# A change to a kernel

A Trainium2 kernel in Tile. Each change is traced through the code before it is run; then its result is given, and at the end why.

## The inputs

From the reference program:

~~~python
D_MODEL = 1024
BATCH = 1
SEQ = 1024
DEPTH = 1
DEC_BATCH = 8
DEC_SEQ = 1
PAST_LEN = 8192
PAGE_SIZE = 128
N_META = 16
D_MIX = D_MODEL
HG_WIDTH = D_MIX // 2
HG_HEAD_DIM = 128
HG_HEADS = HG_WIDTH // HG_HEAD_DIM
HG_CHUNK = 64
SSM_WIDTH = D_MIX - HG_WIDTH
SSM_HEAD_DIM = 64
SSM_HEADS = SSM_WIDTH // SSM_HEAD_DIM
SSM_GROUPS = 2
SSM_STATE = 128
SSM_CHUNK = 128
CONV_WIDTH = 4
CONV_DIM = SSM_WIDTH + 2 * SSM_GROUPS * SSM_STATE
D_FF = 2816
D_IN_PROJ = 4 * HG_WIDTH + SSM_WIDTH + CONV_DIM + SSM_HEADS
SPLITS = (HG_WIDTH, 2 * HG_WIDTH, 3 * HG_WIDTH, 4 * HG_WIDTH,
          4 * HG_WIDTH + SSM_WIDTH, 4 * HG_WIDTH + SSM_WIDTH + CONV_DIM)
EPS = 1e-6
kernel_name = 'hymba_hgrn2_mamba2_macaron_step'
_drawn_inputs = setup_inputs
def setup_inputs(seed: int = 0) -> dict:
    key = jax.random.key(seed)
    ks = jax.random.split(key, 32)
    f32 = jnp.float32
    def nrm(k, shape, scale):
        return scale * jax.random.normal(k, shape, f32)
    L = DEPTH
    dt0 = jnp.exp(jax.random.uniform(ks[20], (L, SSM_HEADS), f32, math.log(1e-3), math.log(1e-1)))
    return {
        'x_prompt': nrm(ks[0], (BATCH, SEQ, D_MODEL), 1.0),
        'x_sample': nrm(ks[1], (DEC_BATCH, DEC_SEQ, D_MODEL), 1.0),
        'state_hgrn': nrm(ks[2], (L, DEC_BATCH, HG_HEADS, HG_HEAD_DIM, HG_HEAD_DIM), 0.3),
        'state_ssm': nrm(ks[3], (L, DEC_BATCH, SSM_HEADS, SSM_HEAD_DIM, SSM_STATE), 0.1),
        'state_conv': nrm(ks[4], (L, DEC_BATCH, CONV_WIDTH - 1, CONV_DIM), 1.0),
        'meta_tokens': nrm(ks[5], (N_META, D_MODEL), 1.0),
        'lb_logits': nrm(ks[6], (L + 1, HG_WIDTH), 0.5),
        'norm_ffn1': 1.0 + nrm(ks[7], (L, D_MODEL), 0.02),
        'w_ffn1_gate': nrm(ks[8], (L, D_MODEL, D_FF), D_MODEL ** -0.5),
        'w_ffn1_up': nrm(ks[9], (L, D_MODEL, D_FF), D_MODEL ** -0.5),
        'w_ffn1_down': nrm(ks[10], (L, D_FF, D_MODEL), D_FF ** -0.5),
        'norm_mix': 1.0 + nrm(ks[11], (L, D_MODEL), 0.02),
        'w_in': nrm(ks[12], (L, D_MODEL, D_IN_PROJ), D_MODEL ** -0.5),
        'hg_norm': 1.0 + nrm(ks[13], (L, HG_WIDTH), 0.02),
        'conv_w': nrm(ks[14], (L, CONV_WIDTH, CONV_DIM), CONV_WIDTH ** -0.5),
        'conv_b': nrm(ks[15], (L, CONV_DIM), 0.01),
        'dt_bias': dt0 + jnp.log(-jnp.expm1(-dt0)),
        'a_log': jnp.log(jax.random.uniform(ks[21], (L, SSM_HEADS), f32, 1.0, 16.0)),
        'd_skip': 1.0 + nrm(ks[16], (L, SSM_HEADS), 0.1),
        'ssm_norm': 1.0 + nrm(ks[17], (L, SSM_WIDTH), 0.02),
        'w_out': nrm(ks[18], (L, D_MIX, D_MODEL), D_MIX ** -0.5),
        'norm_ffn2': 1.0 + nrm(ks[19], (L, D_MODEL), 0.02),
        'w_ffn2_gate': nrm(ks[22], (L, D_MODEL, D_FF), D_MODEL ** -0.5),
        'w_ffn2_up': nrm(ks[23], (L, D_MODEL, D_FF), D_MODEL ** -0.5),
        'w_ffn2_down': nrm(ks[24], (L, D_FF, D_MODEL), D_FF ** -0.5),
        'norm_final': 1.0 + nrm(ks[25], (D_MODEL,), 0.02),
    }
def setup_inputs(seed=0):
    import zlib
    import numpy as np
    out = dict(_drawn_inputs(seed))
    spreads = {}
    factors = {'norm_ffn1': 4.262,
     'hg_norm': 8.0,
     'conv_b': 4.043,
     'ssm_norm': 5.452,
     'norm_ffn2': 8.0,
     'norm_final': 2.804}
    for name, (base, spread) in spreads.items():
        noise = np.random.default_rng([zlib.crc32(name.encode()), seed]).standard_normal(out[name].shape)
        drawn = base * np.exp(spread * noise) if base else spread * noise
        out[name] = __import__('jax').numpy.asarray(drawn.astype(out[name].dtype))
    for name, factor in factors.items():
        out[name] = (out[name] * factor).astype(out[name].dtype)
    return out
~~~

## The kernel

This version passes the check below. Parts that the changes do not touch are left out, as marked.

~~~python
import math
from contextlib import ExitStack
import concourse.bass as bass
import concourse.tile as tile
from concourse import mybir
from concourse.masks import make_identity
from concourse._compat import with_exitstack
F32 = mybir.dt.float32
F32R = mybir.dt.float32r
U8 = mybir.dt.uint8
AF = mybir.ActivationFunctionType
ALU = mybir.AluOpType
PSUM = bass.MemoryType.PSUM
DRAM = bass.MemoryType.DRAM
P = 128
D = 1024
KT = D // P
NM = 16
SEQ = 1024
TP = NM + SEQ
NS = 8
T = TP + NS
DFF = 2816
EPS = 1e-6
Q = T // 4
CHUNKS = [(0, 350), (350, 350), (700, 348)]
TO = T - NM
CHUNKS_O = [(NM, 344), (NM + 344, 344), (NM + 688, 344)]
# ... lines 29 to 35 stand in the diff
C_Q, C_F, C_I, C_G, C_Z, C_X, C_DT = 0, 512, 1024, 1536, 2048, 2560, 3584
class Pack:
    def __init__(self, K, tag="s"):
        self.K = K
        self.tag = tag
        self.left = 0
    def tile(self, shape, dt=F32):
        n = 1
        for s in shape[1:]:
            n *= s
        if n > self.left:
            self.cur = self.K.slot(self.tag)
            self.left = SW
        t = self.cur[: shape[0], SW - self.left : SW - self.left + n]
        self.left -= n
        if len(shape) == 3:
            t = t.rearrange("p (a b) -> p a b", a=shape[1])
        elif len(shape) == 4:
            t = t.rearrange("p (a b c) -> p a b c", a=shape[1], b=shape[2])
        return t
class Core:
    def __init__(self, ctx, tc):
        self.nc = tc.nc
        self.tc = tc
        ent = ctx.enter_context
        self.const = ent(tc.tile_pool(name="const", bufs=1))
        self.wsp = ent(tc.tile_pool(name="wsp", bufs=6))
        self.tmp = ent(tc.tile_pool(name="tmp", bufs=2))
        self.sml = ent(tc.tile_pool(name="sml", bufs=2))
        self.mis = ent(tc.tile_pool(name="mis", bufs=4, space=PSUM))
        self.dram = ent(tc.tile_pool(name="dr", bufs=1, space=DRAM))
        self.big = ent(tc.tile_pool(name="big", bufs=1))
        self.n = 0
        self.junk = None
        self.tokens(T)
        self.banks_ = ent(ExitStack())
        self.banks(1)
    def tokens(self, n):
        self.T, self.Q = n, n // 4
    def banks(self, n):
        self.banks_.close()
        self.acc = self.banks_.enter_context(self.tc.tile_pool(name="acc", bufs=4 if n == 1 else 1, space=PSUM))
        self.pairs = n == 2
        self.turn = 0
    def keep_clock(self, n):
        if self.junk is None:
            c = self.ws()[:, :256]
            self.nc.vector.tensor_copy(c.rearrange("p (a b) -> p a b", a=2), self.ones[1][:, None, :].broadcast_to([P, 2, P]))
            self.junk = c, self.psum()[:, :256]
        c, ps = self.junk
        for _ in range(n):
            self.nc.tensor.matmul(ps, c[:, :P], c, start=True, stop=True)
    def uid(self, s):
        self.n += 1
        return f"{s}_{self.n}"
    def slot(self, tag, w=SW, dt=F32):
        t = self.big.tile([P, SW], dt, tag=tag, name=self.uid(tag), bufs=SLOTS[tag])
        return t[:, :w]
    def t(self, w=CW):
        t = self.tmp.tile([P, 2 * Q], F32, tag="t", name=self.uid("t"), bufs=9)
        return t[:, :w]
    def raw(self, w=512):
        t = self.tmp.tile([P, 512], F32, tag="r", name=self.uid("r"), bufs=8)
        return t[:, :w]
    def psum2(self, i=None):
        assert self.pairs
        if i is None:
            i, self.turn = self.turn, 1 - self.turn
        else:
            self.turn = 1 - i
        return self.acc.tile([P, 2, 512], F32, tag=f"acc{i}", name=self.uid("acc"))
    def psum(self):
        assert not self.pairs
        return self.acc.tile([P, 512], F32, tag="acc", name=self.uid("acc"))
    def psm(self):
        return self.mis.tile([P, 512], F32, tag="mis", name=self.uid("mis"))
    def pack(self, tag="s"):
        return Pack(self, tag)
    def ws(self, dt=F32R):
        return self.wsp.tile([P, 1024], dt, tag="ws", name=self.uid("ws"))
# ... lines 116 to 123 left out
    def split_w(self, raw, t=None):
        t = self.ws() if t is None else t
# ... lines 126 to 136 left out
    def rstd(self, out, ps, w, after=None):
        nc = self.nc
        if after is not None:
# ... lines 140 to 154 left out
        self.K, self.v, self.scale = K, v, scale
        self.w = v.shape[1] // 4
    def root(self):
        K, w = self.K, self.w
# ... lines 159 to 175 left out
        K, w = self.K, self.w
# ... lines 177 to 180 left out
    def __init__(self, K, h, spread=None):
        self.K, self.h, self.spread = K, h, spread
# ... lines 183 to 190 left out
        K = self.K
# ... lines 192 to 200 left out
        K = self.K
# ... lines 202 to 212 left out
        K = self.K
# ... lines 214 to 228 left out
class Spread:
    def __init__(self, K):
        self.K = K
        self.t = None
    def tile(self):
        if self.t is None:
# ... lines 235 to 241 left out
    K.xhi, K.xlo = ([K.slot("u", T, F32R) for k in range(KT)] for i in range(2))
# ... lines 243 to 254 left out
class Blocks:
    def __init__(self, K, half):
        self.K, self.half = K, half
# ... lines 258 to 268 left out
    def sum_(self, p):
        x, y = {5: (7, 1), 6: (3, 5), 7: (3, 7), 4: (2, 6)}[p]
        x, y = self.b[x], self.b[y]
        t = self.b[p] if p == 7 else self.new(p)
        self.K.nc.vector.tensor_sub(t, x, y)
# ... lines 274 to 284 left out
def proj(K, wh, wl, evac, chunks=CHUNKS):
# ... lines 286 to 294 left out
class Fill:
    def __init__(self, K, units):
        self.K = K
        self.units = units
        self.done = set()
        self.jobs, self.period, self.n = [], 1, 0
        self.steps = self.run()
    def run(self):
        K = self.K
# ... lines 304 to 306 left out
        for i, (name, _, begin, seq) in enumerate(self.units):
# ... lines 308 to 319 left out
    def __call__(self, n):
        for _ in range(n):
            next(self.steps, None)
            self.n += 1
            if self.jobs and self.n % self.period == 0:
                self.jobs.pop(0)()
# ... lines 326 to 328 left out
class Steps:
    def __init__(self):
        self.steps = []
        self.at = {}
    def before(self, i, fn):
        self.at.setdefault(max(i, 0), []).append(fn)
    def add(self, mm, post=None):
# ... lines 336 to 339 left out
    def run(self):
        for i, (mm, post) in enumerate(self.steps):
            for fn in self.at.pop(i, ()):
# ... lines 343 to 346 left out
        for i in sorted(self.at):
            for fn in self.at[i]:
                fn()
class Left:
    def __init__(self, K, srcs, n, apart=()):
        self.K, self.n, self.apart = K, n, apart
        self.srcs = dict(zip((1, 7, 4, 2), srcs))
# ... lines 354 to 357 left out
    def sum_(self, p):
        x, y, op = {5: (7, 4, ALU.add), 6: (5, 1, ALU.subtract), 7: (1, 7, ALU.subtract), 3: (2, 6, ALU.subtract)}[p]
        if p not in self.raw:
            self.raw[p] = (self.K.t if p in self.apart else self.K.raw)(self.n * P)
        self.K.nc.vector.tensor_tensor(self.raw[p], self.raw[x], self.raw[y], op)
# ... lines 363 to 371 left out
    def plan(self, S, s0, late, sums):
        for ps, ds, fn in (
            ((1, 7, 4, 2), (-11, -11, -10, -10), self.load),
            (ORDER, [2 * i - 4 + late for i in range(7)], self.hi),
            (ORDER, [2 * i - 3 + late for i in range(7)], self.lo),
            ((5, 6, 7, 3), [d + sums for d in (-7, -7, -6, -5)], self.sum_),
        ):
            for p, d in zip(ps, ds):
                S.before(s0 + d, lambda p=p, fn=fn: fn(p))
    def plan_apart(self, S, s0, uses):
        for p, d in ((7, -10), (4, -9), (1, -9), (2, -7)):
            S.before(s0 + d, lambda p=p: self.load(p))
        for p, d in ((5, -5), (6, -4), (7, -3), (3, -2)):
            S.before(s0 + d, lambda p=p: self.sum_(p))
        for p, d in uses.items():
            S.before(s0 + d - 4, lambda p=p: self.hi(p))
            S.before(s0 + d - 3, lambda p=p: self.lo(p))
def product(K, ps, w, op, n, first, last, more=False):
# ... lines 390 to 395 left out
        self.K, self.w, self.ops, self.n, self.post = K, w, ops, n, post
# ... lines 397 to 408 left out
    def step(self, S, p, c, cs, mis=False):
# ... lines 410 to 418 left out
def halves(t):
    return t.rearrange("p (c t) -> p c t", c=2)
# ... lines 421 to 425 left out
def pair(K, S, wg, wu, f, ops, spread, hid, late_r, tight, first=None):
    nc = K.nc
    fs = slice(f * P, f * P + P)
    s0 = len(S.steps)
    tm = {}
    left = Left(K, [wg[:, 0:4, fs], wu[:, 0:4, fs], wu[:, 4:8, fs], wg[:, 4:8, fs]], 4)
    def temp(n, cs):
        if n not in tm:
            tm[n] = halves(K.t(2 * K.Q))
        return tm[n][:, cs]
    def times_r(n, i, cs, src=None):
        t = temp(n, cs)
        nc.vector.tensor_mul(t, t if src is None else src, spread.lanes(i, cs))
# ... lines 439 to 460 left out
    def product_(n, cs):
        if "h" not in tm:
            tm["h"] = True
            hid.append(K.slot("s", K.T))
        gated(K, f, n, halves(hid[0][:, n * 2 * K.Q : n * 2 * K.Q + 2 * K.Q])[:, cs], temp(f"g{n}", cs), temp(f"u{n}", cs))
    if not first:
        left.plan(S, s0, int(tight), 5 * int(tight))
        Unit(K, left.w, [o.op for o in ops], 4, post).both(S)
        cs = slice(0, 2)
        for i, (fn, *args) in enumerate(((silu, 1, cs), (times_r, "u1", 1, cs), (times_r, "u0", 0, cs), (product_, 0, cs), (product_, 1, cs))):
            S.before(s0 + 12 + i, lambda fn=fn, args=args: fn(*args))
# ... lines 472 to 487 left out
    for i, (fn, *args) in enumerate(((silu, 0, cs), (silu, 1, cs), (times_r, "u0", 0, cs), (product_, 0, cs), (times_r, "u1", 1, cs), (product_, 1, cs))):
        S.before(s0 + late_r + i, lambda fn=fn, args=args: fn(*args))
class Plain:
    def __init__(self, K, w, ops, spread, hid, keep):
        self.K, self.w, self.ops, self.spread, self.hid, self.keep = K, w, ops, spread, hid, keep
        self.g = [None, None]
        self.u = [None, None]
    def place(self, t, n):
        if t[n] is None:
            if t is self.u and self.keep:
                t[n] = halves(self.box()[:, n * 2 * self.K.Q : n * 2 * self.K.Q + 2 * self.K.Q])
            else:
                t[n] = halves(self.K.t(2 * self.K.Q))
        return t[n]
    def box(self):
        if not self.hid:
            self.hid.append(self.K.slot("s", self.K.T))
        return self.hid[0]
    def add(self, S):
        K = self.K
        left = {1: (1, 7, 0), 12: (1, 7, 1), 2: (2, 4, 0), 3: (2, 4, 1)}
        for c, order in enumerate(((1, 2, 12, 3), (1, 12, 2, 3))):
# ... lines 510 to 523 left out
    def late(self, S, at):
# ... lines 525 to 533 left out
        def times(n):
            out = halves(self.box()[:, n * 2 * self.K.Q : n * 2 * self.K.Q + 2 * self.K.Q])
            gated(self.K, int(self.keep), n, out, self.g[n], self.u[n])
        for i, (fn, n) in enumerate(((silu, 0), (silu, 1), (scale, 0), (times, 0), (scale, 1), (times, 1))):
            S.before(at + i, lambda fn=fn, n=n: fn(n))
SUB = (1, 6, 2, 7, 5, 3, 4)
FP = DFF // P // 2
class SubBlocks:
    def __init__(self, K, ops):
        self.K, self.ops = K, ops
    def jobs(self, S, at):
        K = self.K
        nc = K.nc
        b, hi, lo = {}, {}, {}
        w = 2 * K.Q
        def part(t, a):
            return t[:, a * w : a * w + w]
        def join(n, a, c):
            if n == 5:
                b["s"] = K.slot("s", 2 * w)
            b[n] = K.t(w) if n == 6 else part(b["s"], int(n != 5))
            h, l = self.ops[c].op[3]
            nc.vector.tensor_add(b[n], part(h, a).bitcast(F32), part(l, a).bitcast(F32))
        def sub(n, x, y):
            nc.vector.tensor_sub(b[n], b[x], b[y])
        def cast(n):
            s, i = {6: (0, 0), 7: (0, 1), 5: (1, 0), 4: (1, 1)}[n]
            for d, tags in ((hi, "su"), (lo, "ss")):
                if s not in d:
                    d[s] = K.slot(tags[s], 2 * w, F32R)
            self.op[n] = part(hi[s], i), part(lo[s], i)
            nc.scalar.copy(self.op[n][0], b[n])
        def low(n):
            nc.vector.tensor_sub(self.op[n][1], b[n], self.op[n][0].bitcast(F32))
        self.op = {}
        todo = (
            (join, 5, 0, 0), (join, 7, 0, 1), (sub, 5, 7, 5), (join, 6, 1, 1), (sub, 7, 6, 7), (sub, 6, 6, 5), (cast, 7), (low, 7),
            (cast, 6), (join, 4, 1, 0), (low, 6), (sub, 4, 4, 6), (cast, 5), (low, 5), (cast, 4), (low, 4),
        )
        for i, (fn, *args) in zip(at, todo):
            S.before(i, lambda fn=fn, args=args: fn(*args))
# ... lines 575 to 580 left out
class Third:
    def __init__(self, K, lefts, sub):
        self.K, self.lefts, self.sub = K, lefts, sub
        self.w, self.ps = {}, {}
    def plan(self, S, s0):
        for fn, at in (
            (self.sums, (10, 11, 14)),
            (self.hi, (11, 12, 14, 16)),
            (self.lo, (12, 13, 15, 17)),
        ):
            for i, d in enumerate(at):
                S.before(s0 + d, lambda fn=fn, i=i: fn(i))
    def sums(self, i):
        x, y = (l.raw[3] for l in self.lefts)
        sub, add = self.K.nc.vector.tensor_sub, self.K.nc.vector.tensor_add
# ... lines 596 to 608 left out
        src = self.src(i)
# ... lines 610 to 612 left out
        src, t = self.src(i), self.w[i]
# ... lines 614 to 616 left out
        K = self.K
# ... lines 618 to 626 left out
    def post(self, m):
        K = self.K
        nc, ps = K.nc, self.ps
        if m == 1:
            self.v = halves(K.t(2 * K.Q))
# ... lines 632 to 634 left out
        elif m == 2:
            q = K.slot("s", 4 * K.Q)
            self.q = [halves(q[:, f * 2 * K.Q : f * 2 * K.Q + 2 * K.Q]) for f in range(2)]
# ... lines 638 to 645 left out
def two_pairs(K, S, wg, wu, i, ops, spread, hids, sub, before):
    nc = K.nc
    s0 = len(S.steps) - (0 if before else 2)
    tm = [{}, {}]
    lefts = []
    last = i == FP - 1
    uses = {1: 0, 6: 4, 2: 6, 5: 8, 7: 10, 4: 14}, {1: 12, 6: 14, 5: 18, 7: 20, 2: 22, 4: 24} if last else {1: 12, 6: 16, 2: 18, 5: 20, 7: 22, 4: 26}
    if last:
        uses[0][4] = 16
    for n in range(2):
        fs = slice((2 * i + n) * P, (2 * i + n) * P + P)
        lefts.append(Left(K, [wg[:, 0:4, fs], wu[:, 0:4, fs], wu[:, 4:8, fs], wg[:, 4:8, fs]], 4, (3,) if n == 0 else ()))
        lefts[n].plan_apart(S, s0 + 12 * n, {p: d - 12 * n for p, d in uses[n].items()})
    third = Third(K, lefts, sub)
    third.plan(S, s0)
    banks = [{}, {}]
    def bank(f, p, c):
        d = banks[f]
        if p in (7, 4):
            if c not in d:
                d[c] = K.psm()[:, : K.Q]
            return d[c]
        n = {1: "a", 2: "a", 6: "b", 5: "c"}[p]
        if n not in d:
            if n == "a":
                d["pair"] = K.turn
            d[n] = K.psum2(d["pair"] if n == "a" else 1 - d["pair"])[:, :, : K.Q]
        return d[n] if c is None else d[n][:, c]
    def temp(f, n):
        if n not in tm[f]:
            tm[f][n] = halves(K.t(2 * K.Q))
        return tm[f][n]
    def times_r(n, t, src=None):
        nc.vector.tensor_mul(t, t if src is None else src, spread.lanes(n, slice(0, 2)))
    def silu(t):
        nc.scalar.activation(t, t, AF.Silu)
    def out(f, n):
        if not hids[f]:
            hids[f].append(K.slot("s", K.T))
        gated(K, f, n, halves(hids[f][0][:, n * 2 * K.Q : n * 2 * K.Q + 2 * K.Q]), temp(f, f"g{n}"), temp(f, ("v", "u1")[n]))
    def post(f, p, c):
        if p == 1:
            nc.scalar.copy(temp(f, "v"), bank(f, p, None))
        elif p == 6:
            nc.vector.tensor_add(temp(f, "v"), bank(f, p, None), temp(f, "v"))
        elif p == 2:
            times_r(0, temp(f, "g0"), bank(f, p, None))
            silu(temp(f, "g0"))
        elif p == 5:
            nc.vector.tensor_add(temp(f, "g1"), bank(f, p, None), temp(f, "v"))
        elif p == 7:
            nc.vector.tensor_add(temp(f, "u1")[:, c], bank(f, p, c), temp(f, "g1")[:, c])
        elif p == 4:
            nc.vector.tensor_add(temp(f, "v")[:, c], bank(f, p, c), temp(f, "v")[:, c])
    def steps(f, p):
        for c in range(2):
            def mm(c=c):
                new = p in (1, 6, 5, 7)
                product(K, bank(f, p, c), lefts[f].w[p], ops[c].op[p], 4, new, True, not new)
            S.add(mm, (lambda c=c: post(f, p, c)) if c == 1 or p in (7, 4) else None)
            j = len(S.steps) - 1 - s0 - 14
            if 0 <= j < len(SUB):
                S.also(lambda j=j: (third.mm(SUB[j]), third.post(SUB[j])))
    todo = {d: (f, p) for f in range(2) for p, d in uses[f].items()}
    for d in sorted(todo)[: 12 if last else 11]:
        if d == 4 and before:
            before()
        steps(*todo[d])
    def g1(f):
        nc.vector.tensor_add(temp(f, "g1"), third.q[f], temp(f, "g1"))
    for d, fn, *args in (
        (uses[0][4] + 2, lambda: times_r(0, temp(0, "v"))),
        (uses[0][4] + 2, out, 0, 0),
        (22, g1, 0),
        (23, lambda: (times_r(1, temp(0, "g1")), silu(temp(0, "g1")))),
        (24, lambda: times_r(1, temp(0, "u1"))),
        (25, out, 0, 1),
        (26, g1, 1),
        (28, lambda: (times_r(1, temp(1, "g1")), silu(temp(1, "g1")))),
        (28, lambda: times_r(0, temp(1, "v"))),
        (29, out, 1, 0),
        (30, lambda: times_r(1, temp(1, "u1"))),
        (31, out, 1, 1),
    ):
        S.before(s0 + d, lambda fn=fn, args=args: fn(*args))
# ... lines 731 to 752 stand in the diff
        def load(g, c):
            i, n = GROUPS[g]
            op[c][g] = K.slot("u", n * self.K.Q, F32R), K.slot("u", n * self.K.Q, F32R)
            K.nc.sync.dma_start(op[c][g][1].bitcast(F32), self.d[p][:, c, i : i + n].rearrange("p n t -> p (n t)"))
        def hi(g, c):
            hi, lo = op[c][g]
            K.nc.scalar.copy(hi, lo.bitcast(F32))
        def lo(g, c):
            hi, lo = op[c][g]
            K.nc.vector.tensor_sub(lo, lo.bitcast(F32), hi.bitcast(F32))
        for (g, c), l, s in zip([(g, c) for g in range(3) for c in range(2)], *at):
            S.before(l, lambda g=g, c=c: load(g, c))
            S.before(s, lambda g=g, c=c: hi(g, c))
            S.before(s + 1, lambda g=g, c=c: lo(g, c))
        return op
def down(K, S, wdv, hidden, src, h, after):
    nc = K.nc
    s0 = len(S.steps)
    hs = []
    sums, w = {}, {}
    def tiles(j):
        for _ in range(2):
            h.append(K.slot("s", K.T))
            hs.append(h[-1].rearrange("p (c n t) -> p c n t", c=2, n=2))
    def residual(o, at):
        box = []
        def load():
            box.append(K.slot("u", K.T))
            for cs, ap in src(o):
                nc.sync.dma_start(box[0][:, cs], ap)
        S.before(at - 8, load)
        S.before(at, lambda: nc.vector.tensor_add(h[o], h[o], box[0]))
    for o in range(KT):
        residual(o, s0 + 74 + 5 * o)
    def pieces(p, j, g, b, tag, late=0):
        i0, n = GROUPS[g]
        raw = {}
        def load(a):
            i, o = {11: (0, 0), 12: (1, 0), 21: (0, 1), 22: (1, 1)}[a]
            raw[a] = K.raw(n * P)
            nc.sync.dma_start(raw[a].rearrange("p (k c) -> p k c", k=n), wdv[:, 2 * i0 + i : 2 * (i0 + n) : 2, (2 * j + o) * P : (2 * j + o) * P + P])
        def val(x):
            return raw[x] if x in raw else sums[j, g]
        def sum_(x, y, op):
            if p == 5:
                if (j % 2, g) == (0, 0):
                    sums["slots"] = [K.slot("u", 1024) for _ in range(3)]
                sums[j, g] = sums["slots"][g][:, j % 2 * 512 : j % 2 * 512 + n * P]
            nc.vector.tensor_tensor(raw[22] if p == 7 else sums[j, g], val(x), val(y), op)
        def hi():
            src = val({1: 11, 7: 22, 4: 22, 2: 12}.get(p, 0))
            w[p, j, g] = K.ws() if tag is None else K.slot(tag, 1024, F32R)
            nc.scalar.copy(w[p, j, g][:, : n * P], src)
            box.append(src)
        def lo():
            t = w[p, j, g]
            nc.vector.tensor_sub(t[:, 512 : 512 + n * P], box[0], t[:, : n * P].bitcast(F32))
        box = []
        for a in {1: (11,), 5: (21, 22), 6: (11,), 7: (22,), 3: (12,), 4: (22,), 2: (12,)}[p]:
            S.before(b - 13, lambda a=a: load(a))
        if p in (5, 6, 7, 3):
            x, y = {5: (21, 22), 6: (0, 11), 7: (22, 0), 3: (12, 0)}[p]
            S.before(b - 9, lambda: sum_(x, y, ALU.add if p == 5 else ALU.subtract))
        S.before(b - 8 + late, hi)
        S.before(b - 7 + late, lo)
    def matmuls(p, j, g, c, op, ps):
        product(K, ps, w[p, j, g], op[c][g], GROUPS[g][1], g == 0, g == 2)
    def post(p, j, cs, b):
        if p == 1:
            tiles(j)
            for i in range(2):
                for n in range(2):
                    nc.scalar.mul(hs[2 * j + i][:, cs, n], b, 0.5)
            return
        for i, n in {5: ((0, 1), (1, 1)), 6: ((0, 1), (1, 0), (1, 1)), 7: ((1, 0), (1, 1)), 3: ((0, 1),), 4: ((1, 0),), 2: ((0, 0),)}[p]:
            t = hs[2 * j + i][:, cs, n]
            nc.vector.scalar_tensor_tensor(t, b, 0.5 * SIGN.get(p, 1), t, ALU.mult, ALU.add)
        for i, n in {3: ((0, 1), (1, 1)), 4: ((1, 0),), 2: ((0, 0),)}.get(p, ()):
            if then:
                for c in range(cs.start, cs.stop):
                    then(2 * j + i, 2 * c + n)
    for a, p in enumerate(DORDER):
        b = s0 + 24 * a
        if a == 0:
            at = [b + k for k in (-14, -11, -11, -9, -6, -5)], [b + k for k in (-9, -8, -6, -4, -1, 0)]
        else:
            at = [b - 22 + 3 * m for m in range(6)], [b - 16 + k for k in (0, 3, 6, 9, 11, 13)]
        op = hidden.load(S, p, at)
        if a < 6:
            for j in range(KT // 2):
                box = []
                for g in range(3):
                    pieces(p, j, g, b + 6 * j + 2 * g, None)
                    for c in range(2):
                        def mm(p=p, j=j, g=g, c=c, op=op, box=box):
                            if not box:
                                box.append(K.psum2()[:, :, :K.Q])
                            matmuls(p, j, g, c, op, box[0][:, c])
                        S.add(mm, (lambda p=p, j=j, box=box: post(p, j, slice(0, 2), box[0])) if (g, c) == (2, 1) else None)
        else:
            S.before(b, lambda: K.banks(1))
            then = after(S, h, b - 48 + 24, b + 12, b + 24)
            for j in range(KT // 2):
                for g in range(3):
                    pieces(p, j, g, b + 3 * j + g, None if j < 2 else "u", (0, 0, 1, 2, 3, 4)[3 * j + g] if j < 2 else 0)
            for c in range(2):
                for j in range(KT // 2):
                    box = []
                    for g in range(3):
                        def mm(p=p, j=j, g=g, c=c, op=op, box=box):
                            if not box:
                                box.append((K.psum() if c or j else K.psm())[:, :K.Q])
                            matmuls(p, j, g, c, op, box[0])
                        S.add(mm, (lambda p=p, j=j, c=c, box=box: post(p, j, slice(c, c + 1), box[0][:, None])) if g == 2 else None)
def ffn(K, wg, wu, wd, ops, spread, src, first, after, late_r, at, plain=False):
    NF = DFF // P
    wgv = wg.rearrange("(k p) c -> p k c", p=P)
    wuv = wu.rearrange("(k p) c -> p k c", p=P)
    wdv = wd.rearrange("(f p) c -> p f c", p=P)
    E = mybir.EngineType
    with K.tc.manual_schedule(engines={E.PE, E.DVE, E.Activation, E.SP}):
        S = Steps()
        S.before(32 if plain else 14, lambda: K.banks(2))
        hidden = Hidden(K)
        if plain:
            hid = [[], []]
            lefts = [Left(K, [w[:, k : k + 4, f * P : f * P + P] for w, k in ((wgv, 0), (wuv, 0), (wuv, 4), (wgv, 4))], 4) for f in range(2)]
            first(S, *lefts)
            for f in range(2):
# ... lines 882 to 888 stand in the diff
        for i in range(int(plain), NF // 2):
            hid, e = [], []
# ... lines 891 to 904 stand in the diff
    return h
def constants(K, a):
    nc = K.nc
    cst = K.const
    K.ident = cst.tile([P, P], F32, name="ident")
    make_identity(nc, K.ident)
    K.ones = {}
    for n in (1, D):
        K.ones[n] = cst.tile([P, P], F32, name=f"ones{n}")
        nc.vector.memset(K.ones[n], 1.0 / n)
    K.eps = cst.tile([P, 1], F32, name="eps")
    nc.vector.memset(K.eps, EPS)
    K.lna = cst.tile([P, 1], F32, name="lna")
    nc.vector.memset(K.lna, -math.log(2.0) / 3.0)
def parameters(K, a):
    nc = K.nc
    rows = {"norm_mix": 8, "norm_ffn2": 8, "conv_w": 32, "conv_b": 8, "hg_norm": 4, "ssm_norm": 4, "lb_logits": 8}
    off = {}
    n = 8
    prm = K.t(2 * P)
    nc.scalar.dma_start(prm[:8, P : 2 * P], a["norm_ffn1"].rearrange("l (k p) -> (l k) p", p=P))
    for name, r in rows.items():
        off[name] = (n, r)
        nc.gpsimd.dma_start(prm[n - 8 : n - 8 + r, :P], a[name].rearrange("l (k p) -> (l k) p" if len(a[name].shape) == 2 else "l j (k p) -> (l j k) p", p=P))
        n += r
    first = K.const.tile([P, 8], F32, name="col1")
    K.col = K.const.tile([P, n - 8], F32, name="col")
    K.pc = {name: K.col[:, o - 8 : o - 8 + r] for name, (o, r) in off.items()}
    K.pc["norm_ffn1"] = first
    def columns(dst, src):
        m = src.shape[0]
        ps = K.psm()
        nc.tensor.transpose(ps[:, :m], src, K.ident[:m, :m])
        nc.vector.tensor_copy(dst, ps[:, :m])
    return lambda: columns(first, prm[:8, P : 2 * P]), lambda: columns(K.col, prm[: n - 8, :P])
def constants_mix(K, a):
    nc = K.nc
    cst = K.const
    K.st, K.st0 = K.pack(), K.pack("u")
    K.tri = cst.tile([P, P], F32, name="tri")
    nc.gpsimd.affine_select(K.tri, K.ones[1], pattern=[[1, P]], compare_op=ALU.is_ge, fill=0.0, base=0, channel_multiplier=-1)
    K.mid = cst.tile([P, 32], U8, name="mid")
    for r in range(0, P, 32):
        nc.gpsimd.tensor_copy(K.mid[r : r + 32], K.ident[r : r + 32, r : r + 32])
    K.mask = {}
    for m in LEVELS[:5]:
        nb = 64 // m
        f = K.sml.tile([P, 64], F32, tag="mf", name=K.uid("mf"))
        fv = f.rearrange("p (b i) -> p b i", i=m)
        on = K.ones[1][:, :64].rearrange("p (b i) -> p b i", i=m)
        nc.gpsimd.affine_select(fv, on, pattern=[[-2 * m, nb], [0, m]], compare_op=ALU.is_ge, fill=0.0, base=0, channel_multiplier=1)
        nc.gpsimd.affine_select(fv, fv, pattern=[[2 * m, nb], [0, m]], compare_op=ALU.is_ge, fill=0.0, base=m - 1, channel_multiplier=-1)
        u = cst.tile([P, 16], U8, name=f"mask{m}")
        for r in range(0, P, 32):
            nc.gpsimd.tensor_copy(u[r : r + 32], f[r : r + 32, r // 2 : r // 2 + 16])
        K.mask[m] = u
    l0, l1 = K.pc["lb_logits"][:, 0:4], K.pc["lb_logits"][:, 4:8]
    e = K.st0.tile([P, 12])
    nc.vector.tensor_max(e[:, 8:12], l0, l1)
    nc.vector.tensor_sub(e[:, 0:4], l0, e[:, 8:12])
    nc.vector.tensor_sub(e[:, 4:8], l1, e[:, 8:12])
    nc.scalar.activation(e[:, 0:8], e[:, 0:8], AF.Exp)
    nc.vector.tensor_add(e[:, 8:12], e[:, 0:4], e[:, 4:8])
    nc.vector.reciprocal(e[:, 8:12], e[:, 8:12])
    K.lb = cst.tile([P, 4], F32, name="lb")
    K.oml = cst.tile([P, 4], F32, name="oml")
    nc.vector.tensor_mul(K.lb, e[:, 0:4], e[:, 8:12])
    nc.vector.tensor_scalar(K.oml, K.lb, -1.0, 1.0, ALU.mult, ALU.add)
    K.dtb = K.st.tile([P, 8])
    nc.sync.dma_start(K.dtb, a["dt_bias"].to_broadcast([P, 8]))
    K.an = K.st.tile([P, 8])
    nc.sync.dma_start(K.an, a["a_log"].to_broadcast([P, 8]))
    nc.scalar.activation(K.an, K.an, AF.Exp)
    nc.vector.tensor_scalar_mul(K.an, K.an, -1.0)
    K.dcol = K.st.tile([P, 4])
    for hf in range(2):
        nc.sync.dma_start(K.dcol[64 * hf : 64 * hf + 64, :], a["d_skip"].rearrange("l (j f) -> f l j", f=2)[hf].to_broadcast([64, 4]))
    K.sel16 = cst.tile([16, 8], F32, name="sel16")
    s2 = K.sml.tile([16, 8], F32, tag="s2", name="s2", bufs=1)
    nc.gpsimd.affine_select(K.sel16, K.ones[1][:16, :8], pattern=[[-1, 8]], compare_op=ALU.is_equal, fill=0.0, base=0, channel_multiplier=1)
    nc.gpsimd.affine_select(s2, K.ones[1][:16, :8], pattern=[[-1, 8]], compare_op=ALU.is_equal, fill=0.0, base=-8, channel_multiplier=1)
    nc.gpsimd.tensor_add(K.sel16, K.sel16, s2)
class Input:
    def __init__(self, K, a, wcol, ops, spread):
        self.K, self.wcol, self.ops, self.spread = K, wcol, ops, spread
# ... lines 990 to 992 left out
        self.tiles = [(2 * Q * c + t0, min(P, 2 * Q - t0)) for c in range(2) for t0 in range(0, 2 * Q, P)]
# ... lines 994 to 1007 left out
    def place(self, i):
        K = self.K
# ... lines 1010 to 1022 left out
        def scaled(b):
            for q, cs, src in parts(b):
                w = self.wcol[:, 4 * b : 4 * b + 4, None].broadcast_to([P, 4, cs.stop - cs.start])
                K.nc.vector.tensor_tensor(self.block(b, q)[:, :, cs], src, w, ALU.mult)
# ... lines 1027 to 1036 left out
    def place_k(self, k):
        K = self.K
# ... lines 1039 to 1044 left out
        for q, c0, c1 in ((2, 0, Q), (3, Q, 4 * P)):
            out = self.block(k // 4, q)[:, k % 4, : c1 - c0]
# ... lines 1047 to 1055 left out
    def block(self, b, q):
        o = self.ops[q // 2]
        p = {(0, 0): 1, (0, 1): 7, (1, 0): 2, (1, 1): 3}[b, q % 2]
        if p not in o.b:
            o.new(p)
        return o.b[p].rearrange("p (k t) -> p k t", k=4)
# ... lines 1062 to 1067 left out
        self.K.nc.scalar.activation(self.x[i], self.x[i], AF.Square, accum_out=self.st[:n, 0, i : i + 1])
    def store(self):
        dv = self.d.rearrange("(b k p) t -> b p k t", p=P, b=2)
        for q in range(2):
            for b in range(2):
                self.K.nc.sync.dma_start(dv[b][:, :, q * Q : q * Q + Q], self.raw[b, q])
# ... lines 1074 to 1076 left out
    def rms(self):
        K = self.K
        token_rstd(K, *(self.st[:, j] for j in range(3)))
        self.diag = K.slot("u", T)
        for i, (t0, n) in enumerate(self.tiles):
            K.nc.scalar.activation(self.diag[:, t0 : t0 + n], K.ident[:, :n], AF.Identity, scale=self.st[:, 1, i : i + 1])
    def spread_r(self, q):
        K = self.K
# ... lines 1085 to 1125 left out
    K.xs = []
# ... lines 1127 to 1149 left out
    proj_first(K, [unit(k) for k in range(3)])
# ... lines 1151 to 1162 left out
def ssm_decay(K, dtT):
    nc = K.nc
    ps = K.psm()
    for c, (t0, n) in enumerate(CT):
# ... lines 1167 to 1169 left out
        return (K.st if name in ("dt", "dta", "cum", "wdec", "ecl") else K.st0).tile([P, 80])
    K.dt = small("dt")
# ... lines 1172 to 1194 left out
    K.da = da
# ... lines 1196 to 1200 left out
    K.cum = small("cum")
# ... lines 1202 to 1206 left out
    K.wdec = small("wdec")
# ... lines 1208 to 1211 left out
    K.ecl = small("ecl")
# ... lines 1213 to 1217 left out
    K.cumd = K.dram.tile([72, P], F32, name="cumd")
# ... lines 1219 to 1270 left out
        py = K.psm()
# ... lines 1272 to 1309 left out
    K.y = xs
# ... lines 1311 to 1315 left out
    K.dT = K.st.tile([8, 16])
# ... lines 1317 to 1401 left out
def hgrn_unit(K, a, hd, x, u, later=None):
# ... lines 1403 to 1411 left out
        nc.scalar.activation(k, src, AF.Sigmoid, scale=-1.0)
# ... lines 1413 to 1418 left out
    def ev(c0, w, ps):
        (ev_v if later is not None else act)(slice(c0 - first, c0 - first + w), ps)
    def begin():
# ... lines 1422 to 1426 left out
        if later is not None:
# ... lines 1428 to 1431 left out
def hgrn_scan(K, a, o, hd, u, fill, jobs):
# ... lines 1433 to 1435 left out
        return K.sml.tile([r, w], F32, tag=tag, name=K.uid(tag), bufs=1)
# ... lines 1437 to 1439 left out
    p8 = small("p8", 16, 16)
# ... lines 1441 to 1466 left out
    for i, src in enumerate((q, f, kg)):
# ... lines 1468 to 1495 left out
    for li, m in enumerate(LEVELS):
# ... lines 1497 to 1545 left out
        if jobs:
            jobs.pop(0)()
# ... lines 1548 to 1626 left out
def out_proj(K, a, h, part, ops, half, after=None):
# ... lines 1628 to 1648 left out
        self.K, self.o, self.h, self.nf, self.t0, self.bank = K, o, h, nf, t0, bank
    def begin(self):
        K = self.K
# ... lines 1652 to 1671 left out
class LastFinal:
    def __init__(self, K, o, h, nf, t0, n):
        self.K, self.o, self.h, self.nf, self.t0, self.n = K, o, h, nf, t0, n
        self.tiles = [(t0 + c, min(P, n - c)) for c in range(0, n, P)]
# ... lines 1676 to 1678 left out
    def first(self):
        K = self.K
# ... lines 1681 to 1685 left out
        for j, ps in enumerate((K.psum(), K.psum(), K.psm())):
# ... lines 1687 to 1692 left out
    def second(self):
        K, st = self.K, self.st
        self.ps = [K.psum(), K.psum(), K.psm()]
        junk = K.t(3 * P)
        for j, ps in enumerate(self.ps):
            for c, k in enumerate((4, 5, 7)):
                self.transpose(ps, c, k, j)
        for j, ps in enumerate(self.ps):
# ... lines 1701 to 1706 left out
    def third(self):
        K = self.K
        nc = K.nc
        v, r, q = (self.st[:, i] for i in (0, 3, 4))
        sums = K.psm()[:, :3]
        nc.scalar.activation(self.sq[:, : self.n], self.h[6][:, self.t0 : self.t0 + self.n], AF.Square)
        for j, ps in enumerate(self.ps):
            self.transpose(ps, 3, 6, j)
        for j in range(3):
            nc.tensor.matmul(sums[:, j : j + 1], self.sq[:, P * j : P * j + P], K.ones[1][:, :1], start=True, stop=True)
        nc.vector.scalar_tensor_tensor(v, sums, 1.0 / D, v, ALU.mult, ALU.add)
# ... lines 1718 to 1722 left out
        for j, ps in enumerate(self.ps):
# ... lines 1724 to 1731 left out
def body(ctx, tc, a, o):
    nc = tc.nc
    K = Core(ctx, tc)
# ... lines 1735 to 1741 left out
    def before(S, i, *fns):
        for fn in fns:
            S.before(i, (lambda fn=fn: fn[0](*fn[1:])))
    def first1(S, w, w2):
# ... lines 1746 to 1793 left out
        before(S, 3, (o.low, 3), (x.store,))
# ... lines 1795 to 1799 left out
        before(S, 9, (e.cast, 2), (o.sum_, 5), (x.square, 0))
        before(S, 10, (e.low, 2), (e.cast, 3), (w2.load, 1), (w2.load, 7))
        before(S, 11, (e.low, 3), (o.sum_, 6), (o.cast, 6), (x.square, 4), (w2.load, 2), (w2.load, 4))
# ... lines 1803 to 1805 left out
        before(S, 15, (w2.lo, 2), (w2.hi, 4), (o.sum_, 7))
        before(S, 16, (w2.lo, 4), (o.sum_, 4), (o.cast, 7), (x.square, 2))
        before(S, 17, (o.low, 7), (x.square, 3))
        before(S, 18, (e.sum_, 5), (o.cast, 4), (x.square, 5))
        before(S, 19, (o.low, 4), (x.square, 6))
        before(S, 20, (e.sum_, 6), (x.square, 7))
        before(S, 21, (e.sum_, 7), (x.square, 8))
        before(S, 22, (e.sum_, 4))
# ... lines 1814 to 1822 left out
    def after1(S, h, e3, e0, e1):
        nm = Norm(K, h)
        def x_mix(q):
            jobs.extend(plain_x(K, nm, wnm, q))
        jobs = []
        def some(n):
            for _ in range(n):
                if jobs:
                    jobs.pop(0)()
# ... lines 1832 to 1838 left out
        S.before(e0, lambda: new_x(K))
        S.before(e0 + 2, lambda: nm.end(0))
        S.before(e0 + 2, lambda: x_mix(0))
        S.before(e0 + 2, lambda: x_mix(1))
        S.before(e0 + 3, lambda: spill(0))
        for i in range(3, 12):
            S.before(e0 + i, lambda: some(2))
        for q in (2, 3):
            if q == 2:
                S.before(e1, lambda: nm.end(2))
            S.before(e1, lambda q=q: x_mix(q))
        S.before(e1, lambda: some(99))
        S.before(e1, lambda: spill(1))
# ... lines 1852 to 1868 left out
    K.y = K.xs[0:4]
    fill = Fill(K, [ssm_gate(K, a, int(n[1])) if n[0] == "z" else hgrn_unit(K, a, int(n[1]), n[0], us[int(n[1])], later if n in raw else None) for n in order])
    kept, opa = [], []
    with K.tc.manual_schedule(engines={mybir.EngineType.PE}):
# ... lines 1873 to 1876 left out
        jobs = ssm_samples(K, a, o, fill)
# ... lines 1878 to 1881 left out
        for hd in range(NH):
            fill.until(f"v{hd}")
            if hd == 3:
                fill.jobs, fill.period = [lambda i=i: opa.append(split_spilled(i)) for i in range(3)], 16
            pieces = hgrn_scan(K, a, o, hd, us[hd], fill, outs)
            g = us[hd]["g"] if hd < 3 else None
            if hd == 0:
                fill.jobs, fill.period = jobs, 4
# ... lines 1890 to 1941 left out
    def first2(S, w):
# ... lines 1943 to 1947 left out
        o.sum_(5)
# ... lines 1949 to 1952 left out
        o.sum_(6)
# ... lines 1954 to 1956 left out
        o.sum_(7)
        o.cast(7)
        o.low(6)
        o.sum_(4)
# ... lines 1961 to 1965 left out
        for p in (5, 6, 7, 3):
            w.sum_(p)
# ... lines 1968 to 1971 left out
        e.sum_(5)
# ... lines 1973 to 1981 left out
        before(S, 3, (e.sum_, 6), (e.low, 2), (nf2.begin_half, 1))
        before(S, 4, (e.cast, 6), (e.sum_, 7))
        before(S, 5, (e.low, 6), (e.cast, 7))
        before(S, 6, (e.low, 7), (e.sum_, 4), (e.cast, 3))
# ... lines 1986 to 1991 left out
    def after3(S, h, e3, e0, e1):
# ... lines 1993 to 1997 left out
        for t0, bank, at in (
# ... lines 1999 to 2001 left out
            (0, K.psm, (e0 + 1, e0 + 2, e0 + 3)),
            (P, K.psum, (e0 + 2, e0 + 3, e0 + 4)),
            (2 * P, K.psm, (e0 + 5, e0 + 6, e0 + 7)),
        ):
            f = Final(K, o, h, nf, t0, bank)
            for i, fn in zip(at, (f.begin, f.root, f.end)):
                S.before(i, fn)
        last = LastFinal(K, o, h, nf, 4 * P, 2 * P + 8)
        S.before(e1 - 5, last.first)
        S.before(e1 - 2, last.second)
        S.before(e1, last.third)
# ... lines 2013 to 2029 left out
def kernel(**inputs):
# ... lines 2031 to 2040 left out
    for i, (name, shape) in enumerate(_OUTS):
# ... lines 2042 to 2046 left out
~~~

## The check

Each version is built for the chip and then run in the instruction-level simulator with its race detector on. The run must end, and the outputs must be finite and agree with the reference within bounds. A version can fail by a data race, a semaphore race, a deadlock, NaN or inf, wrong values, a read of memory that it has not written, or a refusal by the build. The simulator fills memory that was never written with NaN and refuses most reads of bytes that still belong to an earlier tile. Tile gives a tile its slot at its first write; tiles of one tag take their slots in the order in which the code first writes them, while other ready work may be reordered; a deadlock over slots is found when the kernel is built.

## Change 1, to the kernel above

~~~diff
--- before.py
+++ after.py
@@ -29,7 +29,7 @@
 CW = 350
 SW = 1056
 NH = 4
-SLOTS = {"u": 30, "s": 8}
+SLOTS = {"u": 30, "s": 6}
 NC = 9
 CT = [(128 * c, 128) for c in range(8)] + [(1024, 16)]
 LEVELS = [1, 2, 4, 8, 16, 32, 64]
@@ -731,22 +731,34 @@
     return s0, None if last else lambda: steps(1, 4)
 DORDER = (1, 5, 6, 7, 3, 4, 2)
 GROUPS = [(0, 4), (4, 4), (8, 3)]
-PARTS = (((1, 5, 6, 4), ()), ((7,), (5, 6, 4)), ((2,), (4,)), ((3,), (7, 6, 4)))
 SIGN = {5: -1, 4: -1, 2: -1}
 class Hidden:
     def __init__(self, K):
         self.K = K
         self.d = {p: K.dram.tile([P, 2, FP, self.K.Q], F32, name=K.uid("hd")) for p in ORDER}
-    def put(self, i, hid, n):
+    def plan(self, S, i, block, sums, stores):
         K = self.K
-        src = halves(hid[n // 2][0][:, n % 2 * 2 * K.Q : n % 2 * 2 * K.Q + 2 * K.Q])
-        for p in PARTS[n][0]:
-            K.nc.sync.dma_start(self.d[p][:, :, i, :], src)
-        for p in PARTS[n][1]:
-            K.nc.gpsimd.dma_start(self.d[p][:, :, i, :], src, accum_op=ALU.add)
-    def jobs(self, S, i, hid, *at):
-        for n, d in enumerate(at):
-            S.before(d, lambda n=n: self.put(i, hid, n))
+        b = {}
+        def val(p):
+            return b[p] if p in b else block({1: 0, 12: 1, 2: 2, 3: 3}[p])
+        def sum_(p):
+            x, y, out = {5: (1, 12, None), 7: (3, 12, 12), 6: (7, 1, 1), 4: (6, 2, 2)}[p]
+            t = K.t(2 * K.Q) if out is None else val(out)
+            K.nc.vector.tensor_add(t, val(x), val(y))
+            b[p] = t
+        def store(p):
+            K.nc.sync.dma_start(self.d[p][:, :, i, :], halves(val(p)))
+        for p, at in zip((5, 7, 6, 4), sums):
+            S.before(at, lambda p=p: sum_(p))
+        for p, at in zip((1, 5, 3, 2, 7, 6, 4), stores):
+            S.before(at, lambda p=p: store(p))
+    def boxes(self, hid):
+        w = 2 * self.K.Q
+        return lambda n: hid[n // 2][0][:, n % 2 * w : n % 2 * w + w]
+    def jobs(self, S, i, hid, e0, e1):
+        self.plan(S, i, self.boxes(hid), (e0 + 10, e1 + 5, e1 + 8, e1 + 11), (e0 + 2, e0 + 12, e1 + 3, e1 + 2, e1 + 7, e1 + 10, e1 + 13))
+    def jobs_apart(self, S, i, hid, s0):
+        self.plan(S, i, self.boxes(hid), [s0 + d for d in (26, 32, 36, 39)], [s0 + d for d in (19, 28, 32, 31, 34, 38, 41)])
     def load(self, S, p, at):
         K = self.K
         op = [{}, {}]
@@ -882,7 +894,7 @@
                 p = Plain(K, lefts[f], ops, spread, hid[f], f == 1)
                 p.add(S)
                 p.late(S, late_r + 6 * f)
-            hidden.jobs(S, 0, hid, late_r + 5, late_r + 7, late_r + 11, late_r + 13)
+            hidden.jobs(S, 0, hid, late_r + 2, late_r + 10)
         sub = SubBlocks(K, ops)
         sub.jobs(S, at)
         before = None
@@ -891,14 +903,13 @@
             if i > 1:
                 hid = [[], []]
                 s0, before = two_pairs(K, S, wgv, wuv, i, ops, spread, hid, sub, before)
-                hidden.jobs(S, i, hid, s0 + 19, s0 + 27, s0 + 31, s0 + 33)
+                hidden.jobs_apart(S, i, hid, s0)
                 continue
             for f in (2 * i, 2 * i + 1):
                 hid.append([])
                 pair(K, S, wgv, wuv, f, ops, spread, hid[-1], late_r, f == (2 if plain else 1), first if f == 0 else None)
                 e.append(len(S.steps))
-            e0, e1 = (late_r + 2, e[1]) if i == 0 else e
-            hidden.jobs(S, i, hid, e0 + 4, e0 + 5, e1 + 4, e1 + 5)
+            hidden.jobs(S, i, hid, *([late_r + 2, e[1]] if i == 0 else e))
         h = []
         down(K, S, wdv, hidden, src, h, after)
         S.run()
~~~

### Trace

1. The diff, hunk by hunk.
   - `SLOTS`: tag "s" drops from 8 to 6 slots; "u" stays at 30. `slot` passes it as `bufs=SLOTS[tag]` for tiles `[P, 1056]` F32 in SBUF.
   - `PARTS` and `put` go. `plan`, `boxes` and `jobs_apart` arrive, and `jobs` has a new signature. They touch the DRAM tiles `self.d[p]`, the hid boxes (tag "s") and one new `K.t` tile (tag "t", 9 slots) per call. GpSimd accumulating DMAs become DVE adds plus plain SP stores.
   - Plain call site: `hidden.jobs(S, 0, hid, late_r + 2, late_r + 10)`.
   - Loop call sites: `jobs_apart(S, i, hid, s0)`, and `jobs` with `[late_r + 2, e[1]]` or `e`.

2. Do the new sums give the same seven blocks? Call the boxes n0 to n3. The old `PARTS` puts n0 in 1, 5, 6, 4; n1 in 7, 5, 6, 4; n2 in 2, 4; n3 in 3, 7, 6, 4. So 5 = n0+n1, 7 = n1+n3, 6 = n0+n1+n3, 4 = n0+n1+n2+n3. In the new `sum_`, 5 is val(1)+val(12) = n0+n1; 7 is val(3)+val(12) = n3+n1, written over box 1; 6 is val(7)+val(1), written over box 0; 4 is val(6)+val(2), written over box 2. All four agree. `b[p] = t` makes later `val(7)` find box 1 and `val(6)` find box 0.

3. Is any box overwritten before its plain value is stored or read? In `jobs`, store 1 is at e0+2 and sum 5 at e0+10, both ahead of sum 6 at e1+8. Store 2 is at e1+2, ahead of sum 4 at e1+11. Box 1 is read by sum 5 before sum 7 overwrites it at e1+5. For Plain, e0+10 = late_r+12 and e1+5 = late_r+15, so that order holds. In `jobs_apart`, sum 5 is at 26, sum 7 at 32, store 2 at 31 and sum 4 at 39. The DMA reads and DVE overwrites are of tiles, and Tile adds the waits. Closed.

4. Is each box written before its first read in trace order?
   - Plain: `times` runs at late_r+3 and +5 for f=0, and at +9 and +11 for f=1. Store 1 is at late_r+4, sum 5 at +12, store 2 at +12, store 3 at +13. All follow.
   - `pair` without `first`: products are at s0+15 and s0+16. Seven products over two chunks, as the seven-entry `ORDER` suggests, make 14 steps, so e = s0+14 and store 1 is at s0+16, store 3 at e1+3. These follow.
   - `two_pairs`: `out(0, 0)` is at 18, or at 16+2 = 18 in the last group too, and store 1 is at 19. `out(0, 1)` is at 25 and sum 5 at 26. `out(1, 0)` is at 29 and store 2 at 31. `out(1, 1)` is at 31 and store 3 and sum 7 are at 32.
   Closed.

5. Are the operands legal? `tensor_add` takes F32 SBUF tiles of width 2Q (524 in the first `ffn`) on DVE, the output being a fresh tile or exactly one of the inputs, with identical patterns. The store's destination `self.d[p][:, :, i, :]` is [P, 2, Q] and its source `halves(...)` is [P, 2, Q] too, [P, 2, 262] in the first `ffn`. The SP queue is in the `manual_schedule` engines. The removed GpSimd DMAs took their accumulation order with them; the plain stores now write each slice once. Closed.

6. Now the slot count. Who holds "s" tiles at the same time? In `down`, `tiles(j)` runs `h.append(K.slot("s", K.T))` twice. `post` calls it for p == 1, once for each j in `range(KT // 2)`, that is j = 0, 1, 2, 3. This makes eight separate "s" tiles, each one whole slot.

7. Could the first two be dead when the seventh is first written? `DORDER` starts 1, 5, so p = 1 covers all four j first. With six steps per j, its posts come at steps s0+5, s0+11, s0+17 and s0+23.
   - j=0 first writes h[0] and h[1], j=1 writes h[2] and h[3], j=2 writes h[4] and h[5]. Six slots are then taken even if every earlier "s" tile has been released.
   - j=3 first writes h[6] by `nc.scalar.mul(hs[2 * j + i][:, cs, n], b, 0.5)` and needs a seventh slot.
   - The next access to h[0] is p = 5, j = 0, posted at s0+29: `nc.vector.scalar_tensor_tensor(t, b, 0.5 * SIGN.get(p, 1), t, ...)`, which reads and updates t = hs[0][:, cs, 1]. After it come 6, 7, 3, 4, 2, then `residual`, `nc.vector.tensor_add(h[o], h[o], box[0])` from s0+74.
   So h[0] is live to the end of `down` and its slot cannot be released before then.

8. Can other ready work pass the blocked write and finish h[0]? The block is under `manual_schedule` for PE, DVE, Activation and SP. Even allowing reordering, the release of h[0] needs p = 2 on j = 0. All products before p = 2 use `K.psum2()`, with tags acc0 and acc1 of one buffer each. The p=1, j=3 bank is read by the blocked `scalar.mul`, so it is not released. Its next user, two `psum2` calls later, cannot be first written, and the later products queue behind it. PE never reaches the p = 2 matmuls, because `K.banks(1)` and the final updates of h[0] come after them. The cycle is: h[6] waits for h[0]'s slot; h[0]'s last access waits for PE; PE waits for the bank that the write to h[6] must drain.

9. Does the old count of 8 agree? Eight h tiles in eight slots fit exactly once all other "s" tiles have been released, so the constant in the passing code was the minimum for `down`. The new 6 cannot hold them. The lines left out could only hold further "s" tiles and cannot shrink `h`, which is printed in full.

10. Remaining places. `SubBlocks.cast` holds three "s" tiles (`"su"[0]` and both of `"ss"`), `join` holds one, `Third` holds `q`, and each group holds two hids, now kept until the store at s0+41. With six slots this phase may be tight as well: three cast tiles, one q and two hids already make six, before the next group's hids. Any stall there would also be a slot wait. The new `K.t` for sum 5 is a ninth-slot pressure on tag "t", but a full count needs omitted `Plain` lines and is not formed.

11. Weighing. The arithmetic, order and legality of the rewritten `Hidden` hold up. The cut of "s" to six meets eight simultaneously live `h` tiles on every schedule, and a tile over its slot count waits for ever when no holder's slot can be released before it is written. Tile finds a slot deadlock at build time, before any value or race can be seen. The forecast is a deadlock, in the first `ffn` at the latest in `down`'s p = 1, j = 3.

Verdict before the run: it deadlocks (chance of passing: 2 in 100).

### Result

The version deadlocked.

~~~text
DeadlockException: Deadlock detected!
Tile p8_1513_12015 (needed by I-12016, InstMemset from kernel.py::1452) is waiting for a slot of tag 'p8' of pool 'sml' (bufs=1); all of that tag's slots are held by p8_1361_10912.
Tile mis_35_209 (needed by I-210, InstMatmult from kernel.py::1027) is waiting for a slot of tag 'mis' of pool 'mis' (bufs=4); all of that tag's slots are held by mis_26_167, mis_27_172, mis_32_189, mis_33_194.
Tile s_22_156 (needed by I-157, InstDMACopy from kernel.py::1018) is waiting for a slot of tag 's' of pool 'big' (bufs=6); all of that tag's slots are held by s_10_119, s_11_121, s_16_144, s_20_152, s_21_154, s_9_116.
If the tiles on a line above must be live at the same time, raise bufs= for their tag or give some of them another tag.
  line 2054, in kernel: with _tile.TileContext(nc) as tc:
~~~

## Trying a fix

Steps 6 to 9 found the fault: `"s": 6`. The message's third `Tile` line reports it earlier than `down`: s_22_156, for the DMACopy at line 1018, waits while six "s" tiles hold all six slots. The mis and p8 lines likely follow. Restoring eight serves both places.

~~~diff
--- before.py
+++ after.py
@@ -30,5 +30,5 @@
 SW = 1056
 NH = 4
-SLOTS = {"u": 30, "s": 6}
+SLOTS = {"u": 30, "s": 8}
 NC = 9
 CT = [(128 * c, 128) for c in range(8)] + [(1024, 16)]
~~~

Eight slots hold the eight `h` tiles, and the opening phase regains its passing count and the earlier SBUF total. The longer-lived boxes are the risk: the last group's stores end at its s0+41, about `down`'s s0+15, before h[6] at s0+23. The extra `K.t` for sum 5 comes after group f=0 has used its temporaries, but omitted lines leave the "t" count uncertain. A pass is likely. Chance of passing: 88 in 100.

The patched version passed the check.

The run confirms that eight slots of tag "s" suffice beside the rewritten `Hidden`; the patched version was not run on a chip. The patch cures the fault and gives up only the cut to six slots, adding no order. Eight being the least that `down` needs rests on the count alone, since seven was never run. That the "mis" and `p8` lines follow is a guess at left-out lines.

## Why change 1 failed

The rule is that a first write needs a free slot of its tag, and that a deadlock over slots stops the build; it comes from the message and the stated check. Before the change `SLOTS` gave `slot` eight through `bufs=SLOTS[tag]`, which protected both the early stage and `down`. The early stage is likely around `Input`, whose allocating lines are left out.

On a chip. The build stops while the instructions are being ordered, so no program exists and nothing reaches a chip.

The trace in hindsight. The outcome was right, by the right constant at a different place. Steps 6 to 8 decided it: eight `h` tiles from `tiles(j)` for j = 0 to 3 cannot fit in six slots. That count stands, but the message names an earlier stall, on lines left out, so no run showed the stall in `down` itself. Step 9's "the minimum for `down`" agrees with the patched version. Step 4 is false in "`out(0, 0)` is at 18" for the groups before the last: `uses[0][4]` is 14 there, so `out(0, 0)` is at 16, and it is at 18 only in the last group; store 1 at 19 follows either way. Step 7 is false in "After it come 6, 7, 3, 4, 2, then `residual`": `residual` adds into h[0] at s0+74, during p = 7 and ahead of 3, 4 and 2, and of those products only 6, 3 and 2 touch h[0]. Its conclusion stands, because p = 2 updates h[0] last. Step 8 gives a wrong reason if "come after them" in it means the p = 2 matmuls: `S.before(b, lambda: K.banks(1))` stands ahead of those matmuls. What holds PE back is the bank that the blocked `scalar.mul` must still read, as the rest of that step says. Step 10's "three cast tiles, one q and two hids already make six" adds up; it leaves out `b["s"]`, also an "s" tile, and whether that one is still live beside `q` turns on the positions in `at`, which are not printed. The doubt about tag "t" in step 10 is settled by the patched version, which keeps the new `K.t` call and passes.

To carry over. When a change lowers the slot count of a shared tag, count the tiles of that tag live together in every stage that uses it, the earliest included, against the new count.
